# A change to a kernel

A Trainium2 kernel in raw Bass. Each change is traced through the code before it is run; then its result is given, and at the end why.

## The inputs

From the reference program:

~~~python
D_MODEL = 1024
BATCH = 1
SEQ = 256
DEPTH = 2
N_A = DEPTH // 2
N_B = DEPTH - N_A
LRU_WIDTH = D_MODEL
LRU_HEADS = 8
LRU_BLOCK = LRU_WIDTH // LRU_HEADS
LRU_CONV = 4
LRU_C = 8.0
N_HEADS = 8
HEAD_DIM = D_MODEL // N_HEADS
Q_BLOCK = 128
D_FF = 3 * D_MODEL
FFN_CONV = 3
DN_ALPHA = (2 * DEPTH) ** 0.25
DN_BETA = (8 * DEPTH) ** -0.25
LN_EPS = 1e-5
GRID_W = 64
CTX_LEN = 256
A_GROUPS = 4
A_GROUP_DIM = 128
A_WIDTH = A_GROUPS * A_GROUP_DIM
B_WIDTH = 512
CONV_WIDTH = 31
CONV_PAD = (CONV_WIDTH - 1) // 2
AB_IN = A_WIDTH + 2 * B_WIDTH
AB_MIX = A_WIDTH + B_WIDTH
C_HEADS = 4
C_KV_HEADS = 2
C_GROUP = C_HEADS // C_KV_HEADS
C_HEAD_DIM = 128
C_WIDTH = C_HEADS * C_HEAD_DIM
C_KV_WIDTH = C_KV_HEADS * C_HEAD_DIM
D_HEADS = 4
D_NOPE = 128
D_ROPE = 64
D_V = 128
Q_LORA = 384
KV_LORA = 256
D_WIDTH = D_HEADS * D_V
CD_IN = C_WIDTH + 2 * C_KV_WIDTH + Q_LORA + KV_LORA + D_ROPE
CD_MIX = C_WIDTH + D_WIDTH
ROPE_THETA = 10000.0
N_GROUPS = 4
EXPERTS_PER_GROUP = 8
TOP_K = 2
def setup_inputs(seed=0):
    out = dict(first_inputs(seed))
    for name, value in second_inputs(seed + 1).items():
        if name != "x":
            out[name + "_2"] = value
    return out
def setup_inputs(seed=0):
    import zlib
    import numpy as np
    out = dict(_drawn_inputs(seed))
    spreads = {}
    factors = {'lru_b_in': 3.617,
     'lru_conv_b': 4.266,
     'lru_b_gates': 8.0,
     'lru_b_out': 6.014,
     'ffn_conv_b': 6.565,
     'ctx_2': 3.014,
     'norm_mix_g_2': 3.889,
     'conv_b_2': 7.22,
     'conv_norm_g_2': 5.1,
     'q_norm_g_2': 8.0,
     'k_norm_g_2': 8.0,
     'cq_norm_g_2': 8.0,
     'ckv_norm_g_2': 8.0,
     'router_grp_b_2': 8.0,
     'router_exp_b_2': 5.64}
    for name, (base, spread) in spreads.items():
        noise = np.random.default_rng([zlib.crc32(name.encode()), seed]).standard_normal(out[name].shape)
        drawn = base * np.exp(spread * noise) if base else spread * noise
        out[name] = __import__('jax').numpy.asarray(drawn.astype(out[name].dtype))
    for name, factor in factors.items():
        out[name] = (out[name] * factor).astype(out[name].dtype)
    return out
~~~

## The kernel

This version passes the check below. Parts that the changes do not touch are left out, as marked.

~~~python
from contextlib import ExitStack
import numpy as np
import concourse.bass as bass
from concourse import mybir
ALU = mybir.AluOpType
ACT = mybir.ActivationFunctionType
AX = mybir.AxisListType
F32 = mybir.dt.float32
BF16 = mybir.dt.bfloat16
I32 = mybir.dt.int32
ds = bass.ds
P = 128
D = 1024
KT = D // P
S = 256
N2 = 2 * S
NH = 8
FF = 3 * D
# ... lines 19 to 26 stand in the diff
RMS_EPS = 1e-6
NE = 32
B = 64
NTOK = [2 * S, S]
NBLK = [2 * (((2 * n + NE * B) // B + 1) // 2) for n in NTOK]
CAUSAL = S + P
# ... lines 33 to 39 left out
STATIC, HEAVY, LIGHT = 4, 96, 32
LN_MEAN, LN_STD, LN_VAR = (0, 0, 0, 4), (2, 2, 2, 6), (3, 3, 3, 5)
VEC = {}
# ... lines 43 to 49 left out
]:
    VEC[_name] = _at
    _at += _cols
NVEC = _at
TAB = {}
_at = 0
# ... lines 56 to 62 stand in the diff
    _at += _cols
NTAB = _at
def places():
    order, base, room = [], [], []
    for turn in range(NE // 2):
        mixed = turn in MIXED
# ... lines 69 to 74 left out
def tables():
    t = np.zeros((P, NTAB), np.float32)
    p = np.arange(P)
    put = lambda name, a: t.__setitem__((slice(0, a.shape[0]), slice(TAB[name], TAB[name] + a.shape[1])), a)
# ... lines 79 to 87 left out
    both = lambda a: a.reshape(2, P, S).transpose(1, 0, 2).reshape(P, 2 * S)
# ... lines 89 to 91 left out
    for name, dim in (("c", 128), ("d", 64)):
# ... lines 93 to 97 left out
        put("cos_" + name, np.tile(cos, (P // dim, 1)))
        put("sin_" + name, np.tile(sin, (P // dim, 1)))
    k = np.arange(S).reshape(2, P).T
    mask = (k[:, :, None] < l[None, None, :]).astype(np.float64)
    put("mask", np.concatenate([mask[:, 0, :], mask[:, 1, P:]], 1))
    h = p % 64
# ... lines 104 to 110 stand in the diff
    key = e + (e < STATIC) * (e * 2.0 ** 15 - 2.0 ** 18)
    put("key", np.concatenate([np.tile(key, (NE, 1)), key[:, None]], 1))
    order, base, room = places()
    put("order", np.concatenate([np.tile(order, (NE, 1)), order[:, None]], 1).astype(np.float64))
    put("room", np.stack([base, room], 1).astype(np.float64))
    half = P * np.arange(4 * PAIRS)[None, :] + (2 * (p % B) + p // B)[:, None]
# ... lines 117 to 120 left out
class Chain:
    def __init__(self, eng, sem):
        self.eng, self.sem, self.n, self.turn, self.per, self.start = eng, sem, 0, None, 0, 0
    def mark(self, ins):
        self.n += 1
        ins.then_inc(self.sem, 1)
        return self.n
    def wait(self, n):
        if self.turn is None:
            self.eng.wait_ge(self.sem, n)
        else:
            self.eng.wait_ge(self.sem, self.turn * self.per + n)
    def __call__(self, ins):
        self.wait(self.mark(ins))
    def loop(self, turn, per):
        self.turn, self.per, self.start = turn, per, self.n
    def end_loop(self, turns=None):
        assert self.n - self.start == self.per, (self.n - self.start, self.per)
        self.turn = None
        if turns is not None:
            self.n = self.start + self.per * turns
def build(nc, a):
    ctx = ExitStack()
    with ctx:
        def sb(name, shape, dt=F32):
            return ctx.enter_context(nc.sbuf_tensor(name, shape, dt))
        def sem(name):
            return ctx.enter_context(nc.semaphore(name))
# ... lines 149 to 151 left out
        X = sb("X", [P, KT, N2])
        H, S3 = (ring[:, MSLOTS + j, :].rearrange("p (k n) -> p k n", k=KT) for j in range(2))
        S1 = sb("S1", [P, KT, N2])
        S2 = sb("S2", [P, KT, N2])
        vec = sb("vec", [P, NVEC])
        tab = sb("tab", [P, NTAB])
        std = sb("std", [P, 2, N2])
        modv = sb("modv", [P, 2, 48, 2])
# ... lines 160 to 170 left out
        T = ctx.enter_context(nc.psum_tensor("T", [P, 8, 512], F32))
        def tabv(name, n, off=0, rows=P):
            return tab[0:rows, TAB[name] + off:TAB[name] + off + n]
        def vc(name, i=0, n=1):
            return vec[:, VEC[name] + i:VEC[name] + i + n]
        ident, ones = tabv("ident", P), tabv("ones", P)
        def flat(t):
            return t[:, :, :].rearrange("p a n -> p (a n)")
        def part(t, off, *dims):
            n = int(np.prod(dims))
            v = flat(t)[:, off:off + n]
            if len(dims) == 2:
                return v.rearrange("p (a b) -> p a b", a=dims[0])
            if len(dims) == 3:
                return v.rearrange("p (a b c) -> p a b c", a=dims[0], b=dims[1])
            return v
# ... lines 187 to 191 left out
        chunks, c0 = [], {}
        slot_of, nth, prev, _users = [], [], [], {}
        def add(name, sources, slots):
            c0[name] = len(chunks)
            for src, s_ in zip(sources, slots, strict=True):
                c = len(chunks)
                chunks.append(src)
                slot_of.append(s_)
                users = _users.setdefault(s_, [])
                prev.append(users[-1] if users else None)
# ... lines 202 to 208 stand in the diff
        add("ffn0", [None] * 5 * NJ, ffn_slots(0, 2))
        add("kqv", [cols(a["kv_w"], 0, CH), cols(a["attn_w_q"], 0, CH), cols(a["kv_w"], CH, CH),
                    cols(a["attn_w_q"], CH, CH), cols(a["kv_w"], 2 * CH, CH), cols(a["kv_w"], 3 * CH, CH)],
            (0, 1, 2, 3, 4, 5))
        add("attn_out", [cols(a["attn_w_out"], CH * i, CH) for i in range(2)], (0, 1))
# ... lines 214 to 225 left out
        w_landed = sems("w_landed", SLOTS)
# ... lines 227 to 237 left out
        def bank(u, n=2 * S):
# ... lines 239 to 277 left out
        s_const, s_tab, s_late, s_zero = sem("s_const"), sem("s_tab"), sem("s_late"), sem("s_zero")
        s_x, s_first = sems("s_x", 4), sems("s_first", 4)
        s_cs = sem("s_cs")
        s_sp = sem("s_sp")
        xbr_ready, a_ready = sem("xbr_ready"), sem("a_ready")
        m2_ready, mult_ready, hy_ready = sem("m2_ready"), sem("mult_ready"), sem("hy_ready")
        ln_src, ln_mean, ln_xc, ln_sq, ln_var = sem("ln_src"), sem("ln_mean"), sem("ln_xc"), sem("ln_sq"), sem("ln_var")
        ln_std, ln_nrm, x_ready = sem("ln_std"), sem("ln_nrm"), sem("x_ready")
# ... lines 286 to 292 stand in the diff
        u_zero, x_gate = sem("u_zero"), sem("x_gate")
        n_sq, n_ms, n_std, n_nrm, h_ready = sem("n_sq"), sem("n_ms"), sem("n_std"), sem("n_nrm"), sem("h_ready")
        ln_rs, ln_bc, n_rs, n_bc = sem("ln_rs"), sem("ln_bc"), sem("n_rs"), sem("n_bc")
        yc_ready, yn_ready, yb_ready = sem("yc_ready"), sem("yn_ready"), sem("yb_ready")
        act_own, dve_own = sem("act_own"), sem("dve_own")
        s_out = sem("s_out")
        r = {k: sem(k) for k in (
# ... lines 300 to 303 left out
        cd_sq, cd_qk, cd_n, cd_rot = sem("cd_sq"), sem("cd_qk"), sem("cd_n"), sem("cd_rot")
        so_m, so_n = sem("so_m"), sem("so_n")
        spare_landed = sem("spare_landed")
        sc_done = (32 * PAIRS, 16 * (N_MIX + 1), 16 * (N_WIDE + 1))
        LATE, LATE_N = max(NBLK) + 2, max(NBLK) // 2 - 2 * PAIRS
        early_read, early_came = sem("early_read"), sems("early_came", 5)
# ... lines 310 to 317 left out
        def turn_of_layer(i, t0, l):
            return i if l == 0 else nc.s_assert_within(i - t0, 0, NBLK[l] // 2 - 1, skip_runtime_bounds_check_because=
                                                       "the loop runs from t0 over at most that many turns")
        ybr, xp, xbr, gi, gr, av = (part(S1, 0, 8, S), part(S1, 2048, 8, S), part(S2, 0, 8, S),
                                    part(S2, 2048, 8, S), part(S3, 0, 8, S), part(S3, 2048, 8, S))
        m2, uu, hs = part(H, 0, 8, S), part(H, 2048, 8, S), part(S1, 2048, 8, S)
# ... lines 324 to 330 stand in the diff
                                                (part(S1, 0, 2, 512), 2)) for h in range(n)]
        Hx, Hc = part(H, 0, 8, S), part(H, 2048, 8, S)
        rs_ctx = std[:, 0, S:N2]
        U = part(S2, 0, 4, 2, S + 2 * PADC)
        fa = part(H, 0, 4, 4, 256)
# ... lines 336 to 351 left out
        def spare(c):
            if c == 0:
                return X[:, :, S:N2]
            return tab[:, TAB["dft_d"]:TAB["dft_d"] + 2 * D].rearrange("p (k n) -> p k n", n=S)
        part_home = (tabv("cos_l", D).rearrange("p (f n) -> p f n", f=1), part(S2, 2048, 2, D))
        TT = [NTOK[l] // P for l in range(2)]
        nsq0 = [0, 4, 6, 10, 14, 18]
# ... lines 359 to 375 stand in the diff
            def static(c):
                if prev[c] is not None:
                    released(prev[c])
                src = chunks[c]
                k, n = src.shape[1], src.shape[2]
                sp_.dma_start(slot(c, k, n), src).then_inc(w_landed[slot_of[c]], 16)
            def ffn(l):
                base = c0[f"ffn{l}"]
                up, down, mw = a["ffn_w_up"][l], a["ffn_w_down"][l], a["mod_w"][l]
# ... lines 385 to 410 stand in the diff
                    src = weights[2][l][ds(e, 1)].rearrange("e (c p a) n -> p (e c) a n", c=2, p=P)
                    c = f0 // 2
                    sp_.dma_start(out, src[:, c, f0 - 2 * c:f1 - 2 * c, :]).then_inc(sem_, 16)
                def load(m, w, at=None, sem_=None):
                    if m % 3 == 2:
                        src, dst_ = w.rearrange("e (c p a) n -> p (e c) (a n)", c=2, p=P), mslot(m, 2, 2 * D)
                    else:
                        src, dst_ = w.rearrange("e (p k) n -> p (e k n)", p=P), ring[:, m if at is None else at, :]
                    sp_.dma_start(dst_, src).then_inc(r["landed"][m] if sem_ is None else sem_, 16)
                even, odd = r["a_even"][2 * l:2 * l + 2], r["a_odd"][2 * l:2 * l + 2]
                for m in (3, 4, 5, 2, 0, 1):
                    if l == 0 and m == 0:
                        u = u0["dft2"] + 3
                        sp_.wait_ge(full[u % 4], u // 4 + 1)
                        load_parts(0, 1, 2, part_home[0], part_landed[0])
                    if l == 1 and m == 0:
                        sp_.wait_ge(cd_rot, 2)
# ... lines 428 to 432 left out
                    load(m, weights[m % 3][l][m // 3:m // 3 + 1], sem_=even[m] if m < 2 else None)
                t0 = first_turn(sp_, l)
                if l == 1:
                    u = so_u["a", 15]
                    sp_.wait_ge(full[u % 4], u // 4 + 1)
                    load_parts(0, 2, 3, part_home[1], part_landed[1])
                for j, u in ((1, (u0["out_ab"] + 7, so_u["c", 15])[l]), (0, u0[f"rows{l}"] + 2 * TT[l] - 1)):
                    sp_.wait_ge(full[u % 4], u // 4 + 1)
# ... lines 441 to 444 left out
                def gate_up(i, e):
                    sp_.wait_ge(r["m_full"], 2 * i + 2)
# ... lines 447 to 467 left out
                def turn(i, at, sems_, first_down=0, parts=(False, False), refill=True, ahead=None, nth_part=None):
                    if refill:
                        gate_up_at(expert_of(i + 1, 0), at, sems_)
                    a0, b0 = expert_of(i, 0), expert_of(i, 1)
                    if nth_part is not None:
                        refill_in_parts(nth_part, b0, 3, r["landed"][3:5], 2 * i + 2)
                    else:
                        gate_up(i, b0)
                    if parts[0]:
                        down_rest(i, 0, a0)
                    elif first_down is not None:
                        down(i, 0, a0 if first_down == 0 else expert_of(i + 1, 0))
                    if ahead is not None:
                        refill_in_parts(ahead, expert_of(i + 2, 0), *((MSLOTS, odd) if ahead == 2 else (0, even)), 2 * i + 3)
                    if parts[1]:
                        down_rest(i, 1, b0)
                    else:
                        down(i, 1, b0)
                def late_turn(i):
                    a0, b0 = expert_of(i, 0), expert_of(i, 1)
# ... lines 488 to 541 left out
        def _(pe):
            def landed(c):
                pe.wait_ge(w_landed[slot_of[c]], 16 * nth[c])
            def dense(c, n_tiles, rhs, u, width, k_tiles=KT, n=CH, m0=0, ready=None, each=None):
                w = slot(c, k_tiles, n)
                per = 512 // width
# ... lines 548 to 594 left out
            def layer_norm(i):
# ... lines 596 to 602 left out
                if i % 2 == 0:
                    for b in range(4):
                        ins = pe.matmul(T[:, 4 + b, :], zb[:, 0:P], zb[:, :], start=True, stop=False,
                                        skip_group_check=True)
                    if i == 0:
                        ins.then_inc(g_used, 2)
# ... lines 609 to 615 left out
            def ffn(l):
                base = c0[f"ffn{l}"]
                with pe.Fori(0, NJ // 2) as i:
                    for p in range(2):
                        ca, cb, cd = (base + 5 * p + j for j in (0, 1, 4))
                        wa, wb, wd = slot(ca), slot(cb), slot(cd, MJ, D)
# ... lines 622 to 635 stand in the diff
                            ins.then_inc(g_used, 1)
                        pe.wait_ge(w_landed[slot_of[ca]], i * 16 + 16 * nth[ca])
                        pe.wait_ge(w_landed[slot_of[cb]], i * 16 + 16 * nth[cb])
                        up(0)
                        up(1)
                        pe.wait_ge(w_landed[slot_of[cd]], i * 32 + 16 * nth[cd])
                        down(0)
                        up(2)
# ... lines 644 to 663 stand in the diff
                        pe.wait_ge(n_sq, nsq0[r] + k // 2 + 1)
                    ins = quarter_sums(sq[:, off + k, 0:n], n, k == 0, k == k_tiles - 1)
                ins.then_inc(n_ms, 1)
# ... lines 667 to 674 left out
            def route(l):
# ... lines 676 to 702 left out
                pe.matmul(bank(u)[:, 0:tt * NE], tabv("before", P), rt[:, 0:tt * NE], start=True, stop=False,
                          skip_group_check=True)
# ... lines 705 to 821 left out
                def turn(i, at, sems_, nth_, at1, sems1, nth1, elsewhere=False, homes=(0, 0), late=False, first=False,
                         down_early=False, came=(None, None), next_in_parts=False):
                    turn_hidden(i, 0)
                    if first:
                        up(i, 1, at1, sems1, nth1, in_parts=True)
                    turn_tokens(i + 1)
                    if not first:
                        up(i, 1, at1, sems1, nth1, in_parts=not late, came=came[0])
                    down(i, 0, elsewhere, homes[0])
                    turn_hidden(i, 1)
                    if down_early:
                        down(i, 1, home=homes[1])
                    if not late:
                        up(i + 1, 0, at, sems_, nth_, in_parts=next_in_parts, came=came[1])
                    if not down_early:
                        down(i, 1, home=homes[1])
                    if late:
                        up(i + 1, 0, at, sems_, nth_)
# ... lines 840 to 955 left out
            for what, h in att_order:
# ... lines 957 to 983 left out
                elif what == "b":
# ... lines 985 to 987 left out
                    ins = pe.matmul(bank(u)[:, S:CAUSAL], tabv("suffix", P), ll[:, S:CAUSAL], start=True, stop=True,
                                    skip_group_check=True)
                else:
                    ww = zw_at[h]
                    pe.matmul(bank(u, S), vv[:, 0, h * P:(h + 1) * P], ww[:, 0:S], start=True, stop=False,
                              skip_group_check=True)
# ... lines 994 to 1002 left out
            ffn(1)
            c, ua = c0["in_ab"], u0["in_ab"]
            GATE, VALUE, FOURIER = 0, 1, 2
            def in_ab(unit, i, j, m, src, ready=None):
# ... lines 1007 to 1013 stand in the diff
                    ins = pe.matmul(pair(ua + unit)[:, i, :], slot(c + j)[:, k, m * P:(m + 1) * P], src[:, k, :],
                                    start=(k == 0), stop=(k == KT - 1))
                if i == 1:
                    ins.then_inc(full[(ua + unit) % 4], 1)
# ... lines 1018 to 1224 left out
        def _(act):
# ... lines 1226 to 1232 left out
            def ln_root(i):
                act.wait_ge(ln_var, i + 1)
                A(std[:, 0, 0:S // 4], T[:, LN_VAR[i], 0:S // 4], ACT.Sqrt, scale=1.0 / D, bias=LN_EPS).then_inc(ln_std, 1)
            def ln_bias(i):
                for k in range(KT):
                    act.wait_ge(ln_nrm, 8 * i + k + 1)
                    A(x1[:, k, :], lns[:, k, :], ACT_F, bias=vc("ln_b", 8 * i + k)).then_inc(x_ready, 1)
# ... lines 1240 to 1243 left out
            def ffn(l):
                nc.scalar.preload_act_table(ACT.Gelu_apprx_tanh)
                with act.Fori(0, NJ // 2) as i:
                    for t, m in ((t, t % 4) for t in range(8)):
                        for h in range(2):
                            cw = 3 * 48 * l + 2 * 48 + 24 * h + t
# ... lines 1250 to 1264 stand in the diff
                        wait(2 * j + 1)
                    A(sq[:, off + 2 * j:off + 2 * j + 2, 0:n], src[:, 2 * j:2 * j + 2, 0:n],
                      ACT.Square).then_inc(n_sq, 1)
            def norm_root(r, k_tiles=KT, n=N2):
                act.wait_ge(n_ms, r + 1)
                A(std[:, 0, 0:n // 4], T[:, 7, 0:n // 4], ACT.Sqrt, scale=1.0 / (k_tiles * P), bias=RMS_EPS).then_inc(n_std, 1)
            def norm_shift(shift, n=N2, out=H):
                l, w, q = shift
                for k in range(KT):
                    act.wait_ge(n_nrm, 8 * q + k + 1)
                    for v in range(n // S):
                        ins = A(out[:, k, v * S:(v + 1) * S], out[:, k, v * S:(v + 1) * S], ACT_F,
                                bias=modv[:, l, 24 * w + k, v:v + 1])
                    ins.then_inc(h_ready, 1)
            def norm(r, src, k_tiles=KT, n=N2, sq=S1, off=0, wait=None, shift=None, table=None):
                nc.scalar.preload_act_table(ACT.Sqrt)
                norm_squares(r, src, k_tiles, n, sq, off, wait)
# ... lines 1282 to 1366 left out
                def turn(q):
                    gate(t0 + q, 1)
                    hand_over(q, 0)
                    gate_next(q, False)
                    hand_over(q, 1)
# ... lines 1372 to 1570 left out
            norm(4, X, n=S, wait=lambda k: read(act, u0["out_cd"] + k // 2), shift=(1, 1, 3), table=ACT.Exp)
            route(1)
            experts(1)
            norm(5, X, n=S, sq=S2, wait=lambda k: read(act, u0["comb1"] + k // 2))
        @block.vector
        def _(dve):
            own = Chain(dve, dve_own)
            V = nc.vector
            STT = V.scalar_tensor_tensor
# ... lines 1580 to 1599 left out
            def ffn(l):
                base = c0[f"ffn{l}"]
                if l == 0:
                    dve.sem_inc(f_conv, 2)
                    dve.sem_inc(g_ready, 2)
# ... lines 1605 to 1616 stand in the diff
                        else:
# ... lines 1618 to 1675 stand in the diff
                        in1=T[:, 4 + k // 2, (k % 2) * S:(k % 2 + 1) * S], op0=ALU.mult, op1=ALU.add)\
                        .then_inc(ln_src, 1)
            def norm_rs(r, n=N2):
# ... lines 1679 to 1697 left out
            def rows(l, turn, n):
                step = 4 // TT[l]
                for t in range(TT[l]):
                    oh = onehot[:, t, :]
                    V.tensor_scalar(oh, tabv("iota", P), rel[:, t:t + 1], None, ALU.is_equal)\
                        .then_inc(r["oh_own"], step)
                    dve.wait_ge(r["oh_own"], (0 if turn is None else turn * 5) + (n + step * (t + 1)))
# ... lines 1705 to 1713 left out
            def route(l):
# ... lines 1715 to 1726 left out
                iota = lambda w: tab[:, TAB["iota"]:TAB["iota"] + w].unsqueeze(1).to_broadcast([P, tt, w])
# ... lines 1728 to 1764 left out
                n1 = own.mark(V.tensor_scalar(kcol, bank(u + 1)[0:NE, NE:NE + 1], float(NE), tabv("key", 1, NE, NE),
                                              ALU.mult, ALU.add))
# ... lines 1767 to 1840 left out
                own.mark(V.tensor_scalar(to[:, 0:m], held[:, 0:m], tabv("row_at", 1), float(2 ** 20), ALU.is_le, ALU.mult))
# ... lines 1842 to 1876 left out
                    own(V.tensor_scalar(late, tab[:, TAB["iota"]:TAB["iota"] + nx], 2.0, rt[:, 816 + NE - 1:816 + NE],
                                        ALU.mult, ALU.is_lt))
# ... lines 1879 to 1948 left out
                    own(V.tensor_scalar(onehot[:, t, :], tabv("iota", P), rel[:, t:t + 1], rt[:, 740 + t:741 + t],
                                        ALU.is_equal, ALU.mult))
                    own(V.tensor_scalar(other, tabv("iota", P), rel[:, 4 + t:5 + t], rt[:, 744 + t:745 + t],
                                        ALU.is_equal, ALU.mult))
# ... lines 1953 to 1956 left out
            def combine(l):
# ... lines 1958 to 1965 left out
                for v in range(tt // 2):
                    for j in range(4):
                        u = u0[f"comb{l}"] + 4 * v + j
                        got(dve, u)
                        for i in range(2):
                            k = 2 * j + i
                            ins = STT(out=X[:, k, v * S:(v + 1) * S], in0=pair(u)[:, i, :],
                                      scalar=modv[:, l, 40 + k, v:v + 1], in1=X[:, k, v * S:(v + 1) * S],
# ... lines 1974 to 1979 stand in the diff
            dve.wait_ge(s_sp, 2)
            e, t_, t2, q_ = sp[:, 1, :], sp[:, 2, :], sp[:, 3, :], sp[:, 4, :]
# ... lines 1982 to 1996 left out
            for k in range(8):
                read(dve, u0["lru_x"] + k // 2)
                cw = lambda t: vc("lru_conv_w", 8 * t + k)
# ... lines 2000 to 2028 left out
            ffn(0)
            layer_norm(1)
            def scales(l):
                for q in range(2 * l, 2 * l + 2):
                    w = q % 2
# ... lines 2034 to 2040 stand in the diff
            for k in range(KT):
                STT(out=Hc[:, k, :], in0=X[:, k, S:N2], scalar=gsv[:, 0, k, 1:2], in1=rs_ctx, op0=ALU.mult,
                    op1=ALU.mult).then_inc(c_nrm, 1)
            dve.wait_ge(s_tab, 16)
            mask = tabv("mask", CAUSAL)
            for what, h in att_order:
# ... lines 2047 to 2059 left out
                elif what == "b":
# ... lines 2061 to 2066 left out
                    V.tensor_tensor(zw_at[h], zw_at[h], mask, ALU.mult).then_inc(at_w, 1)
# ... lines 2068 to 2071 left out
            ua = u0["in_ab"]
            last = {}
# ... lines 2074 to 2085 left out
            def taps(m, t, v0, v1):
                y = S3[:, m, :].rearrange("p (a n) -> p a n", a=2)[:, v0:v1, :]
                w = vc("conv_w", 4 * t + m)
                if t == 0:
                    ins = V.tensor_scalar(y, U[:, m, v0:v1, 0:S], w, vc("conv_b", m), ALU.mult, ALU.add)
                else:
                    own.wait(last[m, v0])
                    ins = STT(out=y, in0=U[:, m, v0:v1, t:t + S], scalar=w, in1=y, op0=ALU.mult, op1=ALU.add)
                if t == CONV - 1 and v0 == 0:
                    ins.then_inc(yc_ready, 1)
                else:
                    last[m, v0] = own.mark(ins)
            ctx_taps = [(m, t, 1, 2) for t in range(CONV) for m in range(2)]
            gated_ctx(0)
            for tap in ctx_taps[0:10]:
                taps(*tap)
            norm_rs(0, n=S)
# ... lines 2103 to 2109 stand in the diff
                taps(*tap)
            for m in range(2):
                gated_x(m)
# ... lines 2113 to 2288 left out
    vec = _np.concatenate([tiles(v) for v in (
        g["lru_b_in"], g["lru_conv_w"], g["lru_conv_b"],
        g["lru_b_gates"].reshape(8, 2, 128).transpose(1, 0, 2), g["lru_a_param"], g["lru_b_out"],
        g["ffn_conv_w"], g["ffn_conv_b"], g["ln_g"], g["ln_b"], g["c_2"], g["c_ctx_2"], g["mod_b_2"],
        g["norm_mix_g_2"], g["norm_ffn_g_2"], g["conv_w_2"], g["conv_b_2"], g["conv_norm_g_2"],
        g["q_norm_g_2"], g["k_norm_g_2"], g["cq_norm_g_2"], g["ckv_norm_g_2"], g["final_norm_g_2"])], 1)
# ... lines 2295 to 2313 left out
~~~

## The check

Each version is built for the chip and then run in the instruction-level simulator with its race detector on. The run must end, and the outputs must be finite and agree with the reference within bounds. A version can fail by a data race, a semaphore race, a deadlock, NaN or inf, wrong values, a read of memory that it has not written, or a refusal by the build. The simulator fills memory that was never written with NaN and refuses most reads of bytes that still belong to an earlier tile.

## Change 1, to the kernel above

~~~diff
--- before.py
+++ after.py
@@ -19,8 +19,9 @@
 CH = 512
 NJ = FF // CH
 MJ = CH // P
-SLOTS = 6
+SLOTS = 8
 MSLOTS = 6
+MOD_SLOT = 7
 PAIRS = 7
 ALPHA = (2 * 2) ** 0.25
 LN_EPS = 1e-5
@@ -56,7 +57,7 @@
 for _name, _cols in [
     ("ident", 128), ("suffix", 128), ("before", 128), ("ones", 128), ("swap", 128), ("dft_d", 256),
     ("cos_l", 512), ("sin_l", 512), ("cos_c", 256), ("sin_c", 256), ("cos_d", 256), ("sin_d", 256),
-    ("mask", CAUSAL), ("iota", 128), ("thresh", 8), ("row_at", 3), ("fold", 128), ("fold_swap", 128), ("pick", 33),
+    ("mask", CAUSAL), ("iota", 128), ("thresh", 8), ("row_at", 3), ("fold", 128), ("fold_swap", 128), ("fold_strip", 32),
     ("key", NE + 1), ("order", NE + 1), ("room", 2), ("home", 4 * PAIRS + 2 * N_MIX),
 ]:
     TAB[_name] = _at
@@ -104,7 +105,7 @@
     put("fold", (h[:, None] == h[None, :]).astype(np.float64))
     put("fold_swap", (h[:, None] == (h[None, :] ^ 1)).astype(np.float64))
     put("iota", np.tile(p, (P, 1)).astype(np.float64))
-    put("pick", np.tile(np.arange(33) == 1, (P, 1)).astype(np.float64))
+    put("fold_strip", (p[:, None] % 32 == np.arange(32)[None, :]).astype(np.float64))
     put("thresh", np.tile(np.arange(8) * B, (P, 1)).astype(np.float64))
     put("row_at", np.stack([p % B, B + p % LIGHT, p % LIGHT], 1).astype(np.float64))
     e = np.arange(NE)
@@ -202,7 +203,7 @@
                 users.append(c)
                 nth.append(len(users))
         def ffn_slots(a0, a1):
-            return [x for j in range(NJ) for x in ((a0, a1)[j % 2], (a0, a1)[j % 2] + 1, 4, 4, 5)]
+            return [x for j in range(NJ) for x in ((a0, a1)[j % 2], (a0, a1)[j % 2] + 1, 4, MOD_SLOT, 5)]
         add("lru_in", [cols(a["lru_w_in"], CH * i, CH) for i in (2, 3, 0, 1)], (0, 1, 2, 3))
         add("gates", [a["lru_w_gates"].rearrange("n p g -> p n g")], (4,))
         add("lru_out", [cols(a["lru_w_out"], CH * i, CH) for i in range(2)], (5, 3))
@@ -286,7 +287,7 @@
         f_full, f_id, f_conv, f_gelu = sem("f_full"), sem("f_id"), sem("f_conv"), sem("f_gelu")
         g_ready, g_used = sem("g_ready"), sem("g_used")
         mod_acc_ready, mod_sum, mod_out = sem("mod_acc_ready"), sem("mod_sum"), sem("mod_out")
-        mod_row, mod_turned = sem("mod_row"), sem("mod_turned")
+        f_gate, mod_red = sem("f_gate"), sem("mod_red")
         at_ln, at_l, at_e, at_w0, at_w = sem("at_ln"), sem("at_l"), sem("at_e"), sem("at_w0"), sem("at_w")
         gs_ready = sem("gs_ready")
         c_sq, c_ms, c_std, c_nrm, c_ready = sem("c_sq"), sem("c_ms"), sem("c_std"), sem("c_nrm"), sem("c_ready")
@@ -324,7 +325,8 @@
         hy, lo = part(S3, 0, 8, S), part(S2, 2048, 8, S)
         lns, lxc, lsq = part(H, 0, 8, S), part(S3, 2048, 8, S), part(S3, 0, 8, S)
         hab, gT = part(S1, 0, 2, 2, S), part(S1, 1024, 2, S)
-        macc, mrow = part(S1, 1536, 2, 2, CH), part(S1, 3584, CH)
+        macc, mred = part(S1, 1536, 2, 2, CH), part(S1, 3584, 2, 64)
+        mturn = part(H, 0, 2 * CH)
         kT, vv, qT, oT = part(S1, 0, 8, S), part(S1, 2048, 2, D), part(S2, 0, 8, S), part(S2, 2048, 8, S)
         zs, ze, zl = (part(S3, 1024 * j, 2, 512)[:, :, 0:CAUSAL] for j in range(3))
         zw_at = [v[:, h, 0:CAUSAL] for v, n in ((part(H, 0, 4, 512), 4), (part(S3, 3072, 2, 512), 2),
@@ -359,17 +361,16 @@
         ACT_F = ACT.Identity
         @block.sync
         def _(sp_):
-            def released(c, i=0):
+            def released(c):
                 for l in range(2):
-                    j = c - c0[f"ffn{l}"]
-                    if 0 <= j < 5 * NJ:
-                        t = j // 5
-                        if j % 5 < 2:
-                            sp_.wait_ge(f_full, i * 8 + (24 * l + 4 * t + 4))
-                        elif j % 5 < 4:
-                            sp_.wait_ge(mod_acc_ready, i * 4 + (2 * NJ * l + 2 * t + j % 5 - 1))
+                    t, j = divmod(c - c0[f"ffn{l}"], 5)
+                    if 0 <= t < NJ:
+                        if j < 2:
+                            sp_.wait_ge(f_full, 48 * l + 8 * t + 7 + j)
+                        elif j < 4:
+                            sp_.wait_ge(mod_acc_ready, 2 * NJ * l + 2 * t + j - 1)
                         else:
-                            sp_.wait_ge(g_used, i * 8 + (24 * l + 4 * t + 6))
+                            sp_.wait_ge(g_used, 24 * l + 4 * t + 6)
                         return
                 u = last_unit[c]
                 sp_.wait_ge(full[u % 4], u // 4 + 1)
@@ -385,26 +386,38 @@
                 up = up.rearrange("(k p) n -> p k n", p=P)
                 mw = mw.rearrange("(k p) n -> p k n", p=P)
                 down = down.rearrange("(f p) n -> p f n", p=P)
-                def load(i, p, j, peeled=False):
+                def load(i, p, j):
                     src = (up[:, :, ds(i * (2 * CH) + p * CH, CH)], up[:, :, ds(i * (2 * CH) + (p * CH + FF), CH)],
                            mw[:, :, ds(i * (4 * CH) + 2 * p * CH, CH)], mw[:, :, ds(i * (4 * CH) + (2 * p + 1) * CH, CH)],
                            down[:, ds(i * (2 * MJ) + p * MJ, MJ), :])[j]
                     c = base + 5 * p + j
-                    if peeled:
-                        released(prev[c])
-                    else:
-                        released(prev[c + 10], i - 1)
                     sp_.dma_start(slot(c, src.shape[1], src.shape[2]), src).then_inc(w_landed[slot_of[c]], 16)
-                def pair_of_turns(i, peeled=False):
-                    load(i, 0, 0, peeled)
-                    if not peeled:
-                        load(i - 1, 1, 3)
-                    for p, j in ((0, 1), (0, 2), (0, 4), (1, 0), (0, 3), (1, 1), (1, 2), (1, 4)):
-                        load(i, p, j, peeled)
-                pair_of_turns(0, peeled=True)
-                with sp_.Fori(1, NJ // 2) as i:
-                    pair_of_turns(i)
-                load(NJ // 2 - 1, 1, 3)
+                def up_weights(i, p):
+                    for h in range(2):
+                        sp_.wait_ge(f_full, i * 16 + (48 * l + 8 * p - 16 + 7 + h))
+                        load(i, p, h)
+                def mod_weights(i, p):
+                    for j in range(2):
+                        sp_.wait_ge(mod_acc_ready, i * 4 + (2 * NJ * l + 2 * p - 2 + j + 1))
+                        load(i, p, 2 + j)
+                def down_weights(i, p):
+                    sp_.wait_ge(g_used, i * 8 + (24 * l + 4 * p - 4 + 6))
+                    load(i, p, 4)
+                for p, j in ((0, 0), (0, 1), (0, 2), (0, 4), (1, 0), (1, 1)):
+                    if prev[base + 5 * p + j] is not None:
+                        released(prev[base + 5 * p + j])
+                    load(0, p, j)
+                sp_.wait_ge(x_ready, 16 * l + 8)
+                load(0, 0, 3)
+                with sp_.Fori(0, NJ // 2 - 1) as i:
+                    mod_weights(i, 1)
+                    up_weights(i + 1, 0)
+                    down_weights(i, 1)
+                    mod_weights(i + 1, 0)
+                    up_weights(i + 1, 1)
+                    down_weights(i + 1, 0)
+                mod_weights(NJ // 2 - 1, 1)
+                down_weights(NJ // 2 - 1, 1)
             def moe(l):
                 weights = (a["exp_w_gate"], a["exp_w_up"], a["exp_w_down"])
                 def load_parts(f0, f1, e, out, sem_):
@@ -622,14 +635,25 @@
                         def up(m):
                             pe.wait_ge(f_conv, i * 8 + (4 * p + 24 * l + m + 1))
                             for h, w in ((0, wa), (1, wb)):
+                                if m == 1 and h == 1:
+                                    pe.wait_ge(mod_out, i * 2 + (NJ * l + p + 1))
                                 for k in range(KT):
                                     if p == 0 and m == 0 and h == 0:
                                         pe.wait_ge(x_ready, 16 * l + k + 1)
-                                    ins = pe.matmul(T[:, m % 2, h * S:(h + 1) * S], w[:, k, m * P:(m + 1) * P],
+                                    ins = pe.matmul(T[:, 2 * (m % 2) + h, 0:S], w[:, k, m * P:(m + 1) * P],
                                                     x1[:, k, :], start=(k == 0), stop=(k == KT - 1))
-                            ins.then_inc(f_full, 1)
+                                ins.then_inc(f_full, 1)
+                        def strip_sums():
+                            pe.wait_ge(mod_red, i * 2 + (NJ * l + p + 1))
+                            sums = mred[:, p, :].rearrange("p (a q) -> p q a", q=4)
+                            for q in range(4):
+                                ins = pe.matmul(T[32 * q:32 * q + 32, 3, 0:16], tabv("fold_strip", 32), sums[:, q, :],
+                                                start=True, stop=True)
+                            ins.then_inc(mod_sum, 1)
                         def down(m):
                             pe.wait_ge(g_ready, i * 8 + (4 * p + 24 * l + m + 3))
+                            if m == 3:
+                                strip_sums()
                             for d in range(KT):
                                 ins = pe.matmul(T[:, 4 + d // 2, (d % 2) * S:(d % 2 + 1) * S], wd[:, m, d * P:(d + 1) * P],
                                                 gT[:, m % 2, :], start=False, stop=False, skip_group_check=True)
@@ -644,20 +668,7 @@
                         down(1)
                         up(3)
                         down(2)
-                        pe.wait_ge(mod_acc_ready, i * 4 + (2 * p + 2 * NJ * l + 2))
-                        if p == 0:
-                            pe.wait_ge(mod_out, i + (NJ // 2 * l + 1))
-                        for q in range(4):
-                            ins = pe.matmul(T[32 * q:32 * q + 32, 2, :], tabv("pick", 32, 1 - p),
-                                            macc[:, q // 2, q % 2, :], start=(p == 0), stop=(p == 1),
-                                            skip_group_check=True)
-                        ins.then_inc(mod_sum, 1)
                         down(3)
-                        if p == 1:
-                            pe.wait_ge(mod_row, i + (NJ // 2 * l + 1))
-                            for m in range(4):
-                                ins = pe.transpose(T[:, 3, m * P:(m + 1) * P], mrow[:, m * P:(m + 1) * P], ident)
-                            ins.then_inc(mod_turned, 1)
             def norm_sums(r, k_tiles=KT, n=N2, sq=S1, off=0):
                 for k in range(k_tiles):
                     if k % 2 == 0:
@@ -1007,7 +1018,7 @@
                 if i == 0:
                     take(pe, ua + unit)
                     if (ua + unit) % 4 == 3:
-                        pe.wait_ge(mod_out, NJ + 1)
+                        pe.wait_ge(mod_out, 2 * NJ + 1)
                 for k in range(KT):
                     if ready is not None:
                         pe.wait_ge(ready, k + 1)
@@ -1250,15 +1261,12 @@
                             cb = 48 * l + 24 * h + t
                             if h == 0:
                                 act.wait_ge(g_ready, i * 8 + (24 * l + t + 1))
-                                act.wait_ge(f_full, i * 8 + (24 * l + t + 1))
-                            A(hab[:, m % 2, h, :], T[:, m % 2, h * S:(h + 1) * S], ACT_F,
+                            act.wait_ge(f_full, i * 16 + (48 * l + 2 * t + h + 1))
+                            A(hab[:, m % 2, h, :], T[:, 2 * (m % 2) + h, 0:S], ACT_F,
                               scale=vec[:, ds(i * 8 + (VEC["ffn_conv_w"] + cw), 1)],
                               bias=vec[:, ds(i * 8 + (VEC["ffn_conv_b"] + cb), 1)]).then_inc(f_id, 1)
-                        act.wait_ge(f_conv, i * 8 + (24 * l + t + 3))
+                        act.wait_ge(f_gate, i * 8 + (24 * l + t + 1))
                         A(hab[:, m % 2, 0, :], hab[:, m % 2, 0, :], ACT.Gelu_apprx_tanh).then_inc(f_gelu, 1)
-                        if t == 7:
-                            act.wait_ge(mod_sum, i * 2 + (NJ * l + 2))
-                            A(mrow, T[:, 2, :], ACT.Copy).then_inc(mod_row, 1)
             def norm_squares(r, src, k_tiles=KT, n=N2, sq=S1, off=0, wait=None):
                 for j in range(k_tiles // 2):
                     if wait is not None:
@@ -1605,12 +1613,12 @@
                     dve.sem_inc(mod_out, 1)
                     dve.wait_ge(s_cs, 2)
                 last = {}
-                def mod_steps(i, p, first, n):
-                    for q in range(first, first + n):
-                        j, k, v = q // 16, (q // 2) % 8, q % 2
+                def mod_steps(i, p, nv, first, n):
+                    for q in range(first, min(first + n, 16 * nv)):
+                        j, k, v = q // (8 * nv), q // nv % 8, q % nv
                         c = base + 5 * p + 2 + j
-                        if q % 16 == 0:
-                            dve.wait_ge(w_landed[slot_of[c]], i * 64 + 16 * nth[c])
+                        if k == 0 and v == 0:
+                            dve.wait_ge(w_landed[slot_of[c]], i * 32 + 16 * nth[c])
                         w, sc = slot(c)[:, k, :], cs[:, 8 * v + k:8 * v + k + 1]
                         if k == 0:
                             ins = V.tensor_scalar(macc[:, j, v, :], w, sc, None, ALU.mult)
@@ -1618,58 +1626,107 @@
                             own.wait(last[j, v])
                             ins = STT(out=macc[:, j, v, :], in0=w, scalar=sc, in1=macc[:, j, v, :],
                                       op0=ALU.mult, op1=ALU.add)
-                        if q % 16 == 15:
+                        if k == KT - 1 and v == nv - 1:
                             ins.then_inc(mod_acc_ready, 1)
                         else:
                             last[j, v] = own.mark(ins)
-                def conv_groups(i, p):
-                    for m in range(4):
+                def mod_strips(i, p, nv, j):
+                    if nv > 1:
+                        own.wait(last[j, 0])
+                    dve.wait_ge(mod_acc_ready, i * 4 + (2 * NJ * l + 2 * p + j + 1))
+                    n = nv * CH
+                    turned = own.mark(V.transpose(mturn[:, 0:n], flat_of(macc[:, j, 0:nv, :])))
+                    own.wait(turned)
+                    ins = V.tensor_reduce(mred[:, p, 32 * j:32 * j + 16 * nv], mturn[:, 0:n].rearrange("p (b r) -> p b r", r=32),
+                                          AX.X, ALU.add)
+                    if j == 1:
+                        ins.then_inc(mod_red, 1)
+                def flat_of(v):
+                    return v.rearrange("p v n -> p (v n)")
+                def mod_results(i, p, nv):
+                    dve.wait_ge(mod_sum, i * 2 + (NJ * l + p + 1))
+                    sums = T[:, 3, 0:16].rearrange("p (j v m) -> p j m v", j=2, v=2)[:, :, :, 0:nv]
+                    out = modv[:, l, ds(i * 16 + 8 * p, 8), 0:nv].rearrange("p (j m) v -> p j m v", j=2)
+                    bias = vec[:, ds(i * 16 + (8 * p + VEC["mod_b"] + 48 * l), 8)].rearrange("p (j m) -> p j m", j=2)
+                    V.tensor_tensor(out, sums, bias.unsqueeze(3).to_broadcast([P, 2, 4, nv]), ALU.add).then_inc(mod_out, 1)
+                def turn(i, p, nv, following):
+                    def tap(m, h, w, shift):
+                        cw = 3 * 48 * l + w * 48 + 24 * h + 4 * p + m
+                        return STT(out=hab[:, m % 2, h, shift:S], in0=T[:, 2 * (m % 2) + h, 0:S - shift],
+                                   scalar=vec[:, ds(i * 8 + (VEC["ffn_conv_w"] + cw), 1)],
+                                   in1=hab[:, m % 2, h, shift:S], op0=ALU.mult, op1=ALU.add)
+                    def taps(m, h, first, n):
                         t = 4 * p + m
-                        b = m % 2
-                        def tap(h, w, shift):
-                            cw = 3 * 48 * l + w * 48 + 24 * h + t
-                            return STT(out=hab[:, b, h, shift:S], in0=T[:, b, h * S:(h + 1) * S - shift],
-                                       scalar=vec[:, ds(i * 8 + (VEC["ffn_conv_w"] + cw), 1)],
-                                       in1=hab[:, b, h, shift:S], op0=ALU.mult, op1=ALU.add)
-                        dve.wait_ge(f_id, i * 16 + (48 * l + 2 * t + 2))
-                        n1 = own.mark(tap(0, 1, 1))
-                        n2 = own.mark(tap(1, 1, 1))
+                        dve.wait_ge(f_id, i * 16 + (48 * l + 2 * t + h + 1))
+                        n1 = own.mark(tap(m, h, 1, 1))
+                        mod_steps(i, p, nv, first, n)
                         own.wait(n1)
-                        own.mark(tap(0, 0, 2))
-                        own.wait(n2)
-                        tap(1, 0, 2).then_inc(f_conv, 1)
-                        mod_steps(i, p, (10, 16, 22, 32)[m], (4, 0, 4, 0)[m])
+                        tap(m, h, 0, 2).then_inc((f_gate, f_conv)[h], 1)
+                    def product(m):
+                        t = 4 * p + m
                         dve.wait_ge(f_gelu, i * 8 + (24 * l + t + 1))
+                        dve.wait_ge(f_conv, i * 8 + (24 * l + t + 3))
                         dve.wait_ge(g_used, i * 8 + (24 * l + t + 1))
-                        V.tensor_tensor(gT[:, b, :], hab[:, b, 0, :], hab[:, b, 1, :], ALU.mult).then_inc(g_ready, 1)
-                        mod_steps(i, p, (14, 16, 26, 32)[m], (2, 6, 6, 0)[m])
-                def mod_results(i):
-                    dve.wait_ge(mod_turned, i + (NJ // 2 * l + 1))
-                    sums = T[:, 3, :].rearrange("p (m j v n) -> p j m v n", m=4, j=2, v=2)
-                    for p in range(2):
-                        bias = vec[:, ds(i * 16 + (8 * p + VEC["mod_b"] + 48 * l), 8)]
-                        for j in range(2):
-                            ins = V.tensor_tensor(modv[:, l, ds(i * 16 + (8 * p + 4 * j), 4), :], sums[:, j, :, :, p],
-                                                  bias[:, 4 * j:4 * j + 4].unsqueeze(2).to_broadcast([P, 4, 2]),
-                                                  ALU.add)
-                    ins.then_inc(mod_out, 1)
-                def pair_of_turns(i, more):
-                    conv_groups(i, 0)
-                    dve.wait_ge(mod_sum, i * 2 + (NJ * l + 1))
-                    mod_steps(i, 1, 0, 10)
-                    conv_groups(i, 1)
-                    if more:
-                        dve.wait_ge(mod_sum, i * 2 + (NJ * l + 2))
-                        mod_steps(i + 1, 0, 0, 10)
-                    mod_results(i)
-                per, turns = 2 * (4 * 3 + 30), NJ // 2 - 1
-                mod_steps(0, 0, 0, 10)
-                with dve.Fori(0, turns) as i:
-                    own.loop(i, per)
-                    pair_of_turns(i, True)
-                own.end_loop(turns)
-                last = {key: n + per * (turns - 1) for key, n in last.items()}
-                pair_of_turns(turns, False)
+                        V.tensor_tensor(gT[:, m % 2, :], hab[:, m % 2, 0, :], hab[:, m % 2, 1, :], ALU.mult).then_inc(g_ready, 1)
+                    if nv == 2:
+                        taps(0, 0, 11, 1)
+                        mod_steps(i, p, nv, 12, 2)
+                        taps(0, 1, 14, 1)
+                        mod_steps(i, p, nv, 15, 1)
+                        product(0)
+                        taps(1, 0, 16, 1)
+                        mod_strips(i, p, nv, 0)
+                        mod_steps(i, p, nv, 17, 1)
+                        taps(1, 1, 18, 1)
+                        product(1)
+                        mod_steps(i, p, nv, 19, 5)
+                        taps(2, 0, 24, 1)
+                        mod_steps(i, p, nv, 25, 2)
+                        taps(2, 1, 27, 1)
+                        product(2)
+                        mod_steps(i, p, nv, 28, 4)
+                        mod_strips(i, p, nv, 1)
+                    else:
+                        taps(0, 0, 5, 1)
+                        taps(0, 1, 6, 1)
+                        mod_steps(i, p, nv, 7, 1)
+                        product(0)
+                        taps(1, 0, 8, 1)
+                        mod_strips(i, p, nv, 0)
+                        taps(1, 1, 9, 1)
+                        product(1)
+                        mod_steps(i, p, nv, 10, 2)
+                        taps(2, 0, 12, 1)
+                        mod_steps(i, p, nv, 13, 1)
+                        taps(2, 1, 14, 1)
+                        product(2)
+                        mod_steps(i, p, nv, 15, 1)
+                        mod_strips(i, p, nv, 1)
+                    taps(3, 0, 0, 0)
+                    taps(3, 1, 0, 0)
+                    product(3)
+                    if following is not None:
+                        mod_steps(*following, 0, 3)
+                    mod_results(i, p, nv)
+                    if following is not None:
+                        mod_steps(*following, 3, (2, 8)[following[2] - 1])
+                def streams(i):
+                    return 2 if l == 0 or i == 0 else 1
+                def pair_of_turns(i, nv, following):
+                    turn(i, 0, nv, (i, 1, nv))
+                    turn(i, 1, nv, following)
+                per, turns = 2 * (4 * 2 + 30 + 2), NJ // 2 - 1
+                mod_steps(0, 0, 2, 0, 11)
+                if l == 0:
+                    with dve.Fori(0, turns) as i:
+                        own.loop(i, per)
+                        pair_of_turns(i, 2, (i + 1, 0, 2))
+                    own.end_loop(turns)
+                    last = {key: n + per * (turns - 1) for key, n in last.items()}
+                else:
+                    for i in range(turns):
+                        pair_of_turns(i, streams(i), (i + 1, 0, streams(i + 1)))
+                pair_of_turns(turns, streams(turns), None)
                 dve.wait_ge(g_used, 24 * (l + 1) + 2)
                 for k in range(KT):
                     STT(out=lns[:, k, :], in0=x1[:, k, :], scalar=ALPHA,
@@ -1974,6 +2031,7 @@
                                       op0=ALU.mult, op1=ALU.add)
                         ins.then_inc(free[u % 4], 1)
             V.memset(zb[:, :], 0.0).then_inc(s_zero, 1)
+            V.memset(modv[:, 1, :, :].rearrange("p c v -> p (c v)"), 0.0)
             dve.wait_ge(s_const, 16 * N_CONST)
             STT(out=sp[:, 0, :], in0=vc("lru_a", 0, 8), scalar=-1.0, in1=vc("lru_a", 0, 8), op0=ALU.mult, op1=ALU.max)\
                 .then_inc(s_sp, 1)
@@ -2034,7 +2092,7 @@
                     gain = vc(("norm_mix_g", "norm_ffn_g")[w], 8 * l, 8).unsqueeze(2).to_broadcast([P, 8, 2])
                     own(V.tensor_scalar(gsv[:, q, :, :], modv[:, l, 24 * w + 8:24 * w + 16, :], 1.0, None, ALU.add))
                     own(V.tensor_tensor(gsv[:, q, :, :], gsv[:, q, :, :], gain, ALU.mult))
-            dve.wait_ge(mod_out, NJ // 2 + 1)
+            dve.wait_ge(mod_out, NJ + 1)
             scales(0)
             dve.wait_ge(c_std, 1)
             own(V.reciprocal(rs_ctx, rs_ctx))
@@ -2103,7 +2161,7 @@
             for tap in ctx_taps[10:18]:
                 taps(*tap)
             norm_scale(0, lambda k, v: gsv[:, 0, k, v:v + 1], n=S, out=Hx)
-            dve.wait_ge(mod_out, NJ + 1)
+            dve.wait_ge(mod_out, 2 * NJ + 1)
             scales(1)
             dve.sem_inc(gs_ready, 1)
             for tap in ctx_taps[18:]:
~~~

### Trace

1. Diff, in order:
 - `SLOTS` 6→8, `MOD_SLOT = 7`.
 - Table `pick` (33 columns) becomes `fold_strip` (32).
 - `ffn_slots`: the second modulation chunk moves from ring slot 4 to 7.
 - Semaphores `mod_row`, `mod_turned` become `f_gate`, `mod_red`.
 - `mrow` becomes `mred` (S1 3584..3711); new `mturn` (H 0..1023).
 - SP: `released` and the load schedule are rewritten, with an `x_ready` wait.
 - PE: `up` uses banks 0..3 and increments `f_full` per half; `strip_sums` writes bank 3; picks and transposes go.
 - `in_ab` waits for `2*NJ+1`.
 - ACT: waits per half, `f_gate` before Gelu, no `mrow` copy.
 - DVE: new modulation schedule, transposes, reductions, fewer streams in layer 1.
 - `modv[:, 1]` is memset; the `mod_out` waits change.

2. Slot 7 is memory already in use: `H, S3 = ring[:, MSLOTS + j, :]` with MSLOTS=6 makes it S3. Does the first load overwrite live data? `lsq` and `lxc` fill S3 at 0..2047 and 2048..4095. SP waits `x_ready, 16*l+8`, so 8 for layer 0 and 24 for layer 1. The eighth increment follows `ln_nrm` 8, hence the reads of both. The next layer norm writes S3 after DVE has consumed all the modulation weights. Since layer norm covers S3, nothing held there can outlive it, except `x1`, whose home is left out. The allocation line of `ring` and `slot` is left out too.

3. `mturn` in H 0..1023 overlaps `lns`, which ACT reads in `ln_bias`. The first transpose follows `taps(0, 0)`, so `f_id` ← `f_full` ← `x_ready` 8 orders it. `Hc`, at H 2048 and above, is untouched. `mred` ends at 3712, above `macc`, which ends at 3584.

4. SP by hand, layer 0. Static loads: up of turns 0 and 1, first mod chunk and down of turn 0, then slot 7. `mod_weights(0,1)` waits `mod_acc_ready` 1 and 2, the two releases of turn 0. `up_weights(1,0)` waits `f_full` 16-16+7=7 and 8: turn 0 emits 8, the seventh being the last `wa` use. `down_weights(0,1)` waits `g_used` 6 = 2+4. Middle trip i=1: turn 3 mod waits 5 and 6; turn 4 up waits 23 and 24, the end of turn 2. Tail: turn 5 mod waits 9 and 10, down waits 22 = 2+20. Layer 1 adds 48, 12 and 24. `released` gives the same values. Slots 4 and 7 are loaded once a turn, so `i * 32 + 16*nth` is exact, with no two loads in flight on either semaphore.

5. Can SP order stall? At turn t, DVE needs mod chunk 0 before `mod_results(t-1)`; that load's own wait is only for turn t-1's last step on chunk 0 (step 15 with nv=2). SP then waits `f_full` and `g_used` of finished or running turns, whose `down(3)` needs `mod_red`, issued before `taps(3, ...)`. Nothing there needs a later load, so no cycle closes.

6. Banks. `up(m)` waits `f_conv` t+1; with the initial 2, this means group t-2 is finished, both halves, as DVE completes in order. ACT reads its bank before `f_id`, DVE after it. PE may fill half 1 while half 0 is read, in another bank. Bank 3: `down(3)` waits `g_ready` for product 3, after taps(3,1) read bank 3; only then does `strip_sums` write it. The next write, `up(1)` h=1, waits `mod_out` t+1: initial 1 plus t results. Turn 0 gets 1, turn 5 gets 6, layer 1 starts with 7. Final values 7 and 13 match `NJ + 1` and `2 * NJ + 1`. Before `ffn`, banks 2 and 3 hold layer-norm results; PE passes `x_ready` 8 (24) before touching them. `start=True` in bank 3 clears no open group, since the long sums lie in banks 4..7.

7. ACT and DVE handshakes: `f_gate` is t+1 after the h=0 second tap. `product` waits `f_gelu` t+1, `f_conv` t+3 and `g_used` t+1, covering both halves and the gT slot. ACT's overwrite of hab waits `g_ready` t+1, product t-2.

8. Own chain. Turn with nv=2: 8 tap marks, 32 steps less two that increment `mod_acc_ready`, two transposes: 40, and `per` is 80. Steps run 0-10 ahead, then 11,12-13,14,15,16,17,18,19-23,24,25-26,27,28-31. The 11 marks before the loop and the 11 ending its body are contiguous, so a carried `last` plus `turn*per` is right on trips 0 and 1, and the fix-up adds 80 for the peeled trip. With nv=1: 5 ahead, then 5..15, 16 in all. `(2, 8)[following[2] - 1]` gives 3+2 or 3+8. Layer 1 is unrolled, so `turn` is None.

9. Arithmetic. The Trainium skill's VectorE page says that the transpose works on independent 32×32 blocks. So `mturn[32a+i, 32b+r] = macc[32a+r, 32b+i]`; the reduction over r leaves strip sums in `mred[32a+i, 32j+16v+b]`. `fold_strip` adds the four strips. With b=4m+q, `(a q)` gives a=8j+4v+m at output partition 32q+i, the column 128m+32q+i. `mod_results` reads `(j v m)` accordingly and adds bias 8p+4j+m. Three free dims each, one PSUM input: legal. The matmul output begins at 32q with 32 columns, a permitted column tile.

10. mred reuse: PE reads all 64 columns even for nv=1. Layer 1's i=0 has nv=2 for both p, so columns of v=1 hold finite leftovers; output v=1 is not read. DVE rewrites `mred[:, p]` only after `mod_sum` of earlier turns. `mturn` is rewritten after later own marks have been waited for. macc[j] is overwritten only after its transpose was waited.

11. Layer 1 with v=1 missing: i=0 covers chunks 0..15, shift and scale of the first modulation, for both streams. Chunks 16..47 for v=1 stay zero by the memset; `scales(1)` reads them as defined numbers. The printed consumers use one stream: `norm(4, X, n=S)` and `combine(1)` with `tt // 2` = 1. The `out_cd` gate lines are left out. The memset precedes all other modv work on DVE.

12. `fold_strip` lies where `pick` lay, so it comes by the same load; no printed line still reads `pick`. Two more `w_landed` semaphores leave a total that cannot be formed.

13. Weighing: the riskiest new access is the DMA into slot 7, which is S3, closed by `sp_.wait_ge(x_ready, 16 * l + 8)`; next is bank 3, closed by the `mod_out` wait. No fault follows from the printed lines; the omitted ring size and `x1` home keep some doubt. The forecast is that the version will pass.

Verdict before the run: it passes the check (chance of passing: 80 in 100).

### Result

The version passed the check. It also gave the right result on a Trainium2 chip.

## Why change 1 passed

A near version failed with a data race:

~~~text
PsumBankConflict: PSUM bank conflict (core 0): Activation READ(T) and the earlier PE WRITE(T) both use PSUM bank 0, partitions 0-31, and nothing orders them: the earlier instruction is PE instruction #282 and engine Activation is only synchronized with PE instructions through #274.
Prior Instruction I-2074 :  PE Matmult out=[dt.float32@T_set+256:[[4096, 128], [1, 256]]] in=[dt.float32@X_set+3584:[[4096, 128], [1, 256]], dt.float32@ring_set+7680:[[32768, 128], [1, 128]]] start_tensor_calc=False stop_tensor_calc=True tile_size=(128, 128) tile_position=(0, 0)  update:S[f_full]++1
[cut]
~~~

From that version to this one (the hunks that bear on the fault; 3 others are left out):

~~~diff
--- before.py
+++ after.py
@@ -636,12 +636,23 @@
                             pe.wait_ge(f_conv, i * 8 + (4 * p + 24 * l + m + 1))
                             for h, w in ((0, wa), (1, wb)):
+                                if m == 1 and h == 1:
+                                    pe.wait_ge(mod_out, i * 2 + (NJ * l + p + 1))
                                 for k in range(KT):
                                     if p == 0 and m == 0 and h == 0:
                                         pe.wait_ge(x_ready, 16 * l + k + 1)
-                                    ins = pe.matmul(T[:, m % 2, h * S:(h + 1) * S], w[:, k, m * P:(m + 1) * P],
+                                    ins = pe.matmul(T[:, 2 * (m % 2) + h, 0:S], w[:, k, m * P:(m + 1) * P],
                                                     x1[:, k, :], start=(k == 0), stop=(k == KT - 1))
                                 ins.then_inc(f_full, 1)
+                        def strip_sums():
+                            pe.wait_ge(mod_red, i * 2 + (NJ * l + p + 1))
+                            sums = mred[:, p, :].rearrange("p (a q) -> p q a", q=4)
+                            for q in range(4):
+                                ins = pe.matmul(T[32 * q:32 * q + 32, 3, 0:16], tabv("fold_strip", 32), sums[:, q, :],
+                                                start=True, stop=True)
+                            ins.then_inc(mod_sum, 1)
                         def down(m):
                             pe.wait_ge(g_ready, i * 8 + (4 * p + 24 * l + m + 3))
+                            if m == 3:
+                                strip_sums()
                             for d in range(KT):
                                 ins = pe.matmul(T[:, 4 + d // 2, (d % 2) * S:(d % 2 + 1) * S], wd[:, m, d * P:(d + 1) * P],
@@ -1259,5 +1263,5 @@
                                 act.wait_ge(g_ready, i * 8 + (24 * l + t + 1))
                             act.wait_ge(f_full, i * 16 + (48 * l + 2 * t + h + 1))
-                            A(hab[:, m % 2, h, :], T[:, m % 2, h * S:(h + 1) * S], ACT_F,
+                            A(hab[:, m % 2, h, :], T[:, 2 * (m % 2) + h, 0:S], ACT_F,
                               scale=vec[:, ds(i * 8 + (VEC["ffn_conv_w"] + cw), 1)],
                               bias=vec[:, ds(i * 8 + (VEC["ffn_conv_b"] + cb), 1)]).then_inc(f_id, 1)
@@ -1649,5 +1653,5 @@
                     def tap(m, h, w, shift):
                         cw = 3 * 48 * l + w * 48 + 24 * h + 4 * p + m
-                        return STT(out=hab[:, m % 2, h, shift:S], in0=T[:, m % 2, h * S:(h + 1) * S - shift],
+                        return STT(out=hab[:, m % 2, h, shift:S], in0=T[:, 2 * (m % 2) + h, 0:S - shift],
                                    scalar=vec[:, ds(i * 8 + (VEC["ffn_conv_w"] + cw), 1)],
                                    in1=hab[:, m % 2, h, shift:S], op0=ALU.mult, op1=ALU.add)
~~~

The easiest place to break is the finer handshake in `up`. `f_full` now rises after each half, so ACT starts on half 0 while PE still runs the eight matmuls of half 1.

The near version had these per-half increments but wrote both halves to `T[:, m % 2, h * S:(h + 1) * S]`, one bank. Its message shows that overlap. PE #282 writes `T_set+256`, the second half of bank 0, and updates `f_full`. ACT reads bank 0 synchronized only through #274, eight matmuls earlier, likely the end of half 0.

The deciding rule is the Trainium skill's PSUM page: two engines must not use one bank and quadrant at once, even at disjoint columns. The message applies the same rule.

Here PE writes `T[:, 2 * (m % 2) + h, 0:S]`, and the ACT read and the DVE `tap` use the same index, so the halves lie in different banks. Reuse two groups later waits for `f_conv`. The strip sums share bank 3 with half 1 of odd groups. `down(3)` waits for the last product before them, and `up(1)` at h=1 waits for `mod_out`.

The kernel before the change put both halves in one bank without this conflict of PE and ACT, because its single `f_full` increment came after both.

The trace in hindsight. The forecast was right. Step 6 decided it: it saw that PE may fill half 1 while half 0 is read "in another bank", and traced bank 3 from `g_ready` through `strip_sums` to the `mod_out` wait. The recounts agree: `f_full` 7 and 8, then 23 and 24; `g_used` 6 and 22; 40 marks a turn against `per` 80; `mod_out` 7 and 13. Step 13 ranked the slot 7 load above the banks, yet the near version failed on a bank. Steps 2, 11 and 12 left the home of `x1`, the ring allocation, the `out_cd` lines and the semaphore total open; the passes in simulator and on the chip show no fault from them in these runs.

To carry over. When a completion increment is split so that a reader may start on the first part, check that the producer's remaining parts lie in another PSUM bank or quadrant, not merely in other columns, or that the producer waits for the reader before it writes them. Then check every tenant of the banks newly taken.
